# A change to a kernel

A Trainium2 kernel in raw Bass. Each change is traced through the code before it is run; then its result is given, and at the end why.

## The inputs

From the reference program:

~~~python
D_MODEL = 1024
BATCH = 1
SEQ = 256
DEPTH = 1
MIX_WIDTH = D_MODEL
CONV_CH = MIX_WIDTH // 2
RWKV_CH = MIX_WIDTH - CONV_CH
RWKV_HEAD = 64
RWKV_HEADS = RWKV_CH // RWKV_HEAD
CONV_WIDTH = 31
LORA_W = 64
LORA_A = 64
LORA_G = 128
RWKV_PROJ = 3 * RWKV_CH + LORA_W + LORA_A + LORA_G
IN_PROJ = 2 * CONV_CH + RWKV_PROJ
RWKV_SPLITS = [RWKV_CH, 2 * RWKV_CH, 3 * RWKV_CH, 3 * RWKV_CH + LORA_W, 3 * RWKV_CH + LORA_W + LORA_A]
PEER_HEADS = 8
PEER_NKEYS = 128
PEER_EXPERTS = PEER_NKEYS * PEER_NKEYS
PEER_DQ = 256
PEER_TOPK = 16
PEER_CHUNK = 128
RMS_EPS = 1e-6
LN_EPS = 1e-5
GN_EPS = 64e-5
F32 = jnp.float32
HEAD_DIM = 128
DSA_HEADS = 4
MOBA_HEADS = 4
IDX_HEADS = 8
IDX_DIM = 64
DSA_TOPK_MAX = 256
MOBA_BLOCK = 256
MOBA_TOPK = 3
D_FF = -(-8 * D_MODEL // 768) * 256
ROPE_THETA = 10000.0
EPS = 1e-6
NEG = -1e30
DSA_Q_BLOCK = 128
MOBA_Q_BLOCK = 32
DSA_W = DSA_HEADS * HEAD_DIM
MOBA_W = MOBA_HEADS * HEAD_DIM
IN_W = sum(IN_SIZES)
N_MOD = 6
def setup_inputs(seed=0):
    out = dict(first_inputs(seed))
    for name, value in second_inputs(seed + 1).items():
        if name != "x":
            out[name + "_2"] = value
    return out
def setup_inputs(seed=0):
    import zlib
    import numpy as np
    out = dict(_drawn_inputs(seed))
    spreads = {}
    factors = {'norm_mix_g': 4.509,
     'conv_dw_b': 5.268,
     'conv_ln_w': 6.759,
     'conv_ln_b': 6.914,
     'rwkv_w2': 2.905,
     'rwkv_a0': 4.147,
     'rwkv_k_k': 3.416,
     'rwkv_k_a': 3.591,
     'rwkv_gn_w': 7.424,
     'rwkv_gn_b': 7.369,
     'norm_ffn_g': 8.0,
     'g_mix_norm_2': 5.077,
     'g_ffn_norm_2': 4.07,
     'g_q_dsa_2': 8.0,
     'g_k_dsa_2': 8.0,
     'g_q_moba_2': 8.0,
     'g_k_moba_2': 8.0}
    for name, (base, spread) in spreads.items():
        noise = np.random.default_rng([zlib.crc32(name.encode()), seed]).standard_normal(out[name].shape)
        drawn = base * np.exp(spread * noise) if base else spread * noise
        out[name] = __import__('jax').numpy.asarray(drawn.astype(out[name].dtype))
    for name, factor in factors.items():
        out[name] = (out[name] * factor).astype(out[name].dtype)
    return out
~~~

## The kernel

This version passes the check below. Parts that the changes do not touch are left out, as marked.

~~~python
from contextlib import ExitStack
import numpy as np
import concourse.bass as bass
from concourse import mybir
ALU = mybir.AluOpType
ACT = mybir.ActivationFunctionType
F32 = mybir.dt.float32
U32 = mybir.dt.uint32
F32R = mybir.dt.float32r
AX_X = mybir.AxisListType.X
P = 128
D = 1024
KT = D // P
# ... lines 14 to 21 left out
HEADS, NKEYS, TOPK = 8, 128, 16
# ... lines 23 to 30 left out
RING = 4
SLOT = KT * 512
GRING = 8
VECS = [("ada_b", 48), ("norm_mix_g", 8), ("conv_dw_w", TAPS * CT), ("conv_dw_b", CT), ("conv_ln_w", CT),
        ("conv_ln_b", CT), ("rwkv_mu", NPROJ), ("rwkv_w0", CT), ("rwkv_a0", CT), ("rwkv_k_k", CT),
        ("rwkv_k_a", CT), ("rwkv_r_k", CT), ("rwkv_gn_w", CT), ("rwkv_gn_b", CT), ("norm_ffn_g", 8),
        ("final_g", 8), ("c", 8), ("c_2", 8), ("b_mod_2", 48), ("g_mix_norm_2", 8), ("g_ffn_norm_2", 8),
        ("g_q_dsa_2", 1), ("g_k_dsa_2", 1), ("g_q_moba_2", 1), ("g_k_moba_2", 1)]
VCOL, _n = {}, 0
for _name, _w in VECS:
    VCOL[_name] = _n
    _n += _w
NVEC = _n
CONSTS = [("ident", P), ("ones", P), ("bones", P), ("dS", C), ("oS", C), ("mS", C), ("mI", C), ("dL", C),
          ("oL", C), ("eye", C), ("chunk", T), ("iota", TOPK)]
CCOL, _n = {}, 0
for _name, _w in CONSTS:
    CCOL[_name] = (_n, _w)
    _n += _w
# ... lines 50 to 57 stand in the diff
NSLOTS = _n
def shape_constants():
    c = np.zeros((P, NCONST), np.float32)
    def put(name, a):
        o, w = CCOL[name]
        c[:, o:o + w] = a
    r = np.arange(P)[:, None] % C
    q = np.arange(C)[None, :]
    same = r // 16 == q // 16
    put("ident", np.eye(P))
    put("ones", 1.0)
# ... lines 69 to 79 left out
    for n, dim in enumerate((HD, 64)):
# ... lines 81 to 95 left out
def build(nc, xT_in, vecs_in, consts_in, slots_in, experts_in, out):
    with ExitStack() as ctx:
# ... lines 98 to 101 left out
        psum = [ctx.enter_context(nc.psum_tensor(f"bank{i}", [P, 512], F32)) for i in range(8)]
# ... lines 103 to 109 left out
        mod1 = sb("mod1", [P, 48])
        mod2 = sb("mod2", [P, 48])
        gain = sb("gain", [P, 4, KT])
        csil = sb("csil", [P, 2, KT])
        rstd = sb("rstd", [P, T])
        epsc = sb("epsc", [P, 4])
        ARENA = 28832
        arena_at = -(-nc.sbuf_base // 32) * 32
        arena = sb("arena", [P, ARENA])
        ring_r = nc.alloc_sbuf_tensor_at("ring_r", [P, RING, SLOT], F32R, offset=ring_at)
        def area(at, *shape, rounded=False):
            n = int(np.prod(shape))
            assert at + n <= ARENA, (at, shape)
            a = arena[:, at:at + n]
            if rounded:
                a = nc.alloc_sbuf_tensor_at(f"rounded{at}", [P, n], F32R, offset=arena_at + 4 * at)[:, :]
            if len(shape) == 1:
                return a
            names = "abcde"[:len(shape)]
            kw = {k: s for k, s in zip(names[1:], shape[1:])}
            return a.rearrange(f"p ({' '.join(names)}) -> p {' '.join(names)}", **kw)
# ... lines 131 to 133 left out
        def vcol(name, j=0, n=1):
            return vec[:, VCOL[name] + j:VCOL[name] + j + n]
# ... lines 136 to 138 left out
        def slot(n, width=512, kts=KT, rounded=False):
            return (ring_r if rounded else ring)[:, n % RING, 0:kts * width].rearrange("p (k n) -> p k n", k=kts)
# ... lines 141 to 144 left out
        def load_slots(eng, first, last):
            for n in range(first, min(last, NSLOTS)):
# ... lines 147 to 149 left out
        def after(name, part=None):
# ... lines 151 to 156 left out
            def __init__(self, eng, s):
                self.eng, self.s, self.n = eng, s, 0
            def __call__(self, ins):
                self.n += 1
                done(self.eng, ins, self.s, self.n)
        seq_v, seq_a, seq_g = sem("seq_v"), sem("seq_a"), sem("seq_g")
        chains = {}
        def chain(key, eng, s):
            if key not in chains:
                chains[key] = Chain(eng, s)
            chains[key].eng = eng
# ... lines 168 to 203 stand in the diff
            g(pool.tensor_tensor(w[:, 0:4], w[:, 0:4], w[:, 4:8], ALU.add))
            g(pool.tensor_tensor(w[:, 0:2], w[:, 0:2], w[:, 2:4], ALU.add))
            g(pool.tensor_tensor(accs[q % 2], w[:, 0, :], w[:, 1, :], ALU.add))
# ... lines 207 to 213 stand in the diff
            ins.then_inc(gv_col, 1)
        def pe_mod(pe, first, last):
            for q in range(first, last):
                pe_mod_row(pe, q)
                if q > first:
                    pe_mod_cols(pe, q - 1)
            pe_mod_cols(pe, last - 1)
        c_ready, in_ready = sem("c_ready"), sem("in_ready")
        with nc.Block() as block:
            @block.sync
            def _(sp):
# ... lines 225 to 228 left out
                load_slots(sp, 2, after("ada"))
            @block.scalar
            def _(act):
                act.wait_ge(in_ready, 48)
                act.activation(csil[:, 0, :], vcol("c", 0, 8), ACT.Silu).then_inc(c_ready, 1)
                act.activation(csil[:, 1, :], vcol("c_2", 0, 8), ACT.Silu).then_inc(c_ready, 1)
                for q in range(4):
                    act_mod_row(act, q)
            @block.tensor
            def _(pe):
                pe.wait_ge(c_ready, 2)
                pe_mod(pe, 0, 4)
            @block.vector
            def _(dve):
                v = chain("v", dve, seq_v)
                for j, e in enumerate((RMS_EPS, LN_EPS, GN_EPS, 1.0)):
# ... lines 245 to 247 left out
                v(dve.tensor_tensor(mod1[:, 0:16], psum[7][:, 0:16], vcol("ada_b", 0, 16), ALU.add))
                v(dve.scalar_tensor_tensor(gain[:, 0, :], mod1[:, 8:16], 1.0, vcol("norm_mix_g", 0, 8), ALU.add, ALU.mult))
# ... lines 250 to 302 left out
        mix_norm = Norm(gain[:, 0, :], mod1[:, 0:8])
# ... lines 304 to 307 left out
        class Split:
            count = xcount = 0
            def __init__(self, pieces, kts, x, at, mm, buffers=6, x_split=None):
# ... lines 311 to 314 left out
                self.hi = area(at, buffers, kts, P, rounded=True)
                at += buffers * kts * P
                if x_split:
                    self.xh, self.xl = x_split
                else:
                    n = x.shape[1]
                    self.xh = area(at, n, T, rounded=True)
                    self.xl = area(at + n * T, n, T, rounded=True)
            def weights(self, i, rounded=False):
                n, width, col, _ = self.pieces[i]
                return slot(n, width, self.kts, rounded)[:, :, col:col + P]
            def act_x_pair(self, act, k):
                act.copy(self.xh[:, k:k + 2], self.x[:, k:k + 2]).then_inc(split_xhi, 1)
# ... lines 328 to 335 left out
            def act_hi(self, act, i):
                if i < len(self.pieces):
# ... lines 338 to 340 left out
                    act.copy(self.hi[:, i % self.buffers], self.weights(i)).then_inc(split_hi, 1)
# ... lines 342 to 373 left out
        SPLIT = 8
        win = Split([(SLOTS["w_in"][0] + s, 512, col, i) for i, (s, col) in enumerate(w_in_tiles[:SPLIT])],
                    KT, uT, 10496, in_mm)
        with nc.Block() as block:
            @block.sync
            def _(sp):
                load_slots(sp, after("ada"), after("ada2"))
            @block.gpsimd
            def _(pool):
                pool.memset(pB[:, :, 0:1], 0.0).then_inc(in_zero, 1)
# ... lines 384 to 390 stand in the diff
                    if i >= 5:
                        pe.wait_ge(in_ev, i - 4)
                    dst = psum[i % 5][:, 0:T]
                    if i < SPLIT:
                        ins = win.pe_products(pe, i, dst)
                    else:
                        n = SLOTS["w_in"][0] + s
                        if col == 0:
                            wait_slot(pe, n)
                        for k in range(KT):
                            ins = pe.matmul(dst, slot(n)[:, k, col:col + P], uT[:, k, :], start=(k == 0), stop=(k == KT - 1))
# ... lines 402 to 411 left out
                for q in range(ROWS, IN_W_IN):
                    pe_mod_sums(pe, q)
            @block.scalar
            def _(act):
                s0 = SLOTS["w_in"][0]
                mix_norm.act(act, win)
                for i in range(22):
# ... lines 419 to 423 left out
                    if i < 4:
                        ins = act.copy(ypad[:, i, TAPS - 1:], src)
                    elif i < 8:
                        ins = act.activation(mixT[:, i - 4, :], src, ACT.Sigmoid)
                    else:
                        ins = act.copy(pB[:, i - 8, 1:], src)
# ... lines 430 to 437 left out
            def _(dve):
# ... lines 439 to 446 left out
                for j in range(TAPS):
                    for ct in range(CT):
                        n = j * CT + ct
                        src, wc = ypad[:, ct, j:j + T], vcol("conv_dw_w", n)
                        if j == 0:
                            dve.wait_ge(in_glu, ct + 1)
                            ins = dve.tensor_scalar(mixT[:, ct, :], src, wc, vcol("conv_dw_b", ct), ALU.mult, ALU.add)
                        else:
                            dve.wait_ge(cv_acc, n - CT + 1)
                            ins = dve.scalar_tensor_tensor(mixT[:, ct, :], src, wc, mixT[:, ct, :], ALU.mult, ALU.add)
# ... lines 457 to 464 left out
                for ct in range(CT):
                    dve.wait_ge(cv_acc, TAPS * CT + ct + 1)
                    v(dve.scalar_tensor_tensor(mixT[:, ct, :], mixT[:, ct, :], vcol("conv_ln_w", ct), var,
                                               ALU.mult, ALU.mult))
                    dve.tensor_scalar(mixT[:, ct, :], mixT[:, ct, :], vcol("conv_ln_b", ct), None,
                                      ALU.add).then_inc(cv_out, 1)
# ... lines 471 to 482 left out
        assert B0 + 18704 <= ARENA - 1024
        def by_chunk(a):
            return a.rearrange("p c (n t) -> p c n t", n=NC)
        rw = {x: sem("rw_" + x) for x in ("zero", "xs", "th", "sg", "lora", "sigw", "a", "g", "L", "D", "sq",
                                          "ss", "nrm", "kap", "bs", "rs", "rk", "bonus", "gout", "ssmax")}
        with nc.Block() as block:
            @block.sync
            def _(sp):
                load_slots(sp, after("ada2"), GV[IN_PREP - 1][1] + 1 + RING)
            @block.gpsimd
            def _(pool):
                g = chain("g", pool, seq_g)
                for b in (BDk, BDb, BDc, BDr, BDv):
                    g(pool.memset(b[0:64, :, :, 1, :], 0.0))
                    g(pool.memset(b[64:128, :, :, 0, :], 0.0))
                pool.memset(dec[:, :, :, 0:1], 1.0).then_inc(rw["zero"], 1)
                pool.wait_ge(rw["xs"], NPROJ)
                for hh in range(2):
# ... lines 501 to 507 stand in the diff
                for i in (12, 13, *range(12)):
                    dve.scalar_tensor_tensor(xs[:, i, :], xs[:, i, :], vcol("rwkv_mu", i), pB[:, i, 1:T + 1],
                                             ALU.mult, ALU.add).then_inc(rw["xs"], 1)
                dve.wait_ge(rw["xs"], NPROJ)
                r, k = xs[:, 0:4, :], xs[:, 4:8, :]
                for ct in range(CT):
                    ins = dve.tensor_scalar(T4[:, ct, :], k[:, ct, :], vcol("rwkv_k_k", ct), None, ALU.mult)
                    v(ins)
                dve.tensor_tensor(bv, T4, T4, ALU.mult).then_inc(rw["sq"], 1)
                dve.wait_ge(rw["sigw"], CT)
                v(dve.tensor_scalar(T2, T0, -float(np.exp(np.float64(-0.5))), None, ALU.mult))
                for ct in range(CT):
                    dve.tensor_tensor_scan(T3[:, ct, :], cst("chunk"), T2[:, ct, :], 0.0, ALU.mult,
                                           ALU.add).then_inc(rw["L"], 1)
                dve.wait_ge(rw["a"], CT)
                dve.wait_ge(rw["L"], CT)
                for ct in range(CT):
                    v(dve.tensor_scalar(T0[:, ct, :], T1[:, ct, :], -1.0, vcol("rwkv_k_a", ct), ALU.add, ALU.mult))
                v(dve.scalar_tensor_tensor(T0, T0, 1.0, k, ALU.add, ALU.mult))
                for ct in range(CT):
                    v(dve.tensor_scalar(T2[:, ct, :], r[:, ct, :], vcol("rwkv_r_k", ct), None, ALU.mult))
# ... lines 529 to 552 left out
            def _(act):
# ... lines 554 to 556 left out
                for ct in range(CT):
                    act.wait_ge(rw["lora"], ct // 2 + 1)
                    col = slice((ct % 2) * T, (ct % 2 + 1) * T)
                    act.activation(T0[:, ct, :], psum[ct // 2][:, col], ACT.Sigmoid,
                                   bias=vcol("rwkv_w0", ct)).then_inc(rw["sigw"], 1)
                    act.activation(T1[:, ct, :], psum[2 + ct // 2][:, col], ACT.Sigmoid,
                                   bias=vcol("rwkv_a0", ct)).then_inc(rw["a"], 1)
                for h in range(2):
                    act.wait_ge(rw["g"], h + 1)
                    act.copy(gate[:, 2 * h:2 * h + 2, :], psum[4 - 4 * h][:, :].rearrange("p (c t) -> p c t", c=2)
# ... lines 567 to 582 left out
                for hh in range(2):
                    s = slice(64 * hh, 64 * hh + 64)
                    act.copy(BDc[s, :, :, hh, :], RH[s, :, :, 0, :])
                    act.copy(BDr[s, :, :, hh, :], RH[s, :, :, 1, :])
                    act.copy(BDb[s, :, :, hh, :], bS[s])
            @block.tensor
            def _(pe):
                n = SLOTS["lora"][0]
                wait_slot(pe, n)
                lora = ring[:, n % RING, :]
                pe.wait_ge(rw["th"], 1)
                pe.wait_ge(rw["sg"], 1)
                def col(ct):
                    return slice((ct % 2) * T, (ct % 2 + 1) * T)
                for ct in range(CT):
                    wc = slice(ct * P, ct * P + P)
                    pe.matmul(psum[ct // 2][:, col(ct)], lora[0:64, wc], th[0:64], start=True, stop=True)
                    ins = pe.matmul(psum[2 + ct // 2][:, col(ct)], lora[64:128, wc], xs[64:128, 12, :], start=True, stop=True)
                    if ct % 2:
                        ins.then_inc(rw["lora"], 1)
                for h in range(2):
                    if h:
                        pe.wait_ge(rw["sigw"], 2)
                    for ct in (2 * h, 2 * h + 1):
                        ins = pe.matmul(psum[4 - 4 * h][:, col(ct)], lora[:, CH + ct * P:CH + ct * P + P], sg,
# ... lines 608 to 614 left out
                for ct in range(CT):
                    ins = pe.matmul(psum[1 + ct // 2][:, col(ct)], bones, bv[:, ct, :], start=True, stop=True)
# ... lines 617 to 621 left out
                for ct in range(CT):
                    ins = pe.matmul(psum[3 + ct // 2][:, col(ct)], bones, T2[:, ct, :], start=True, stop=True)
                    if ct % 2:
                        ins.then_inc(rw["bonus"], 1)
                for q in range(IN_W_IN, IN_PREP):
                    pe_mod_sums(pe, q)
        def bdm(at):
            return area(at, CT, P)
        names = ["Po", "Q", "QT", "N", "RB", "RK", "tb", "tk"]
        mat = {n: bdm(i * 512) for i, n in enumerate(names)}
# ... lines 632 to 644 left out
        class Steps:
            (G1, G3, G2, TV, P2, M2, TB, TK, L1R, L1W, L2R, L2W, L3R, L3W, RN, Q_, QT_, Z_, Q2T, Y_, U_, S_,
             Y) = range(23)
            COUNT = 2 * 23
        S = Steps
        NEEDS = {S.P2: S.G3, S.M2: S.G3, S.L1R: S.M2, S.L1W: S.M2, S.L2R: S.L1W, S.L2W: S.L1W, S.L3R: S.L2W,
                 S.L3W: S.L2W, S.Q_: S.L3W, S.QT_: S.L3W, S.Z_: S.QT_, S.Q2T: S.QT_, S.Y_: S.Q2T, S.RN: S.TV,
                 S.U_: S.Y_, S.S_: S.U_, S.Y: S.U_}
        HALVES = (0, 1)
        with nc.Block() as block:
            @block.sync
            def _(sp):
                load_slots(sp, GV[IN_PREP - 1][1] + 1 + RING, after("mod2"))
            @block.gpsimd
            def _(pool):
                g = chain("g", pool, seq_g)
                for n in names:
                    if n not in ("tb", "tk"):
                        g(pool.memset(mat[n][0:64, :, C:P], 0.0))
                        g(pool.memset(mat[n][64:128, :, 0:C], 0.0))
                for a in (RP[0][:, :, 0, :], WM[0][:, :, 0, :], RP[1][:, :, 1, :], WM[1][:, :, 1, :]):
                    g(pool.memset(a[0:64, :, C:P], 0.0))
                    g(pool.memset(a[64:128, :, 0:C], 0.0))
# ... lines 668 to 681 stand in the diff
                        if need > 0:
                            pe.wait_ge(rc_ev, need)
                        return n % 7
                    def products(k, terms, n=P):
                        for h in HALVES:
                            b = begin(k, h)
                            for j in range(2):
                                for i, (l, r_) in enumerate(terms):
                                    ins = pe.matmul(psum[b][:, j * n:(j + 1) * n], l(2 * h + j), r_(2 * h + j),
# ... lines 691 to 697 stand in the diff
                            for j in range(2):
                                ins = pe.transpose(psum[b][:, j * P:(j + 1) * P], src(2 * h + j), ident)
                            ins.then_inc(rc_mm, 1)
                    def both(a):
                        return lambda ct: a[:, ct].rearrange("p a x -> p (a x)")
                    def part(a, i):
                        return lambda ct: a[:, ct, i, :]
                    def bd(a):
                        return lambda ct: a[:, ct, c].rearrange("p h t -> p (h t)")
                    def m(name):
                        return lambda ct: mat[name][:, ct, :]
# ... lines 709 to 718 left out
                    for old, (k, kw) in enumerate(((S.L1R, S.L1W), (S.L2R, S.L2W))):
                        products(k, [(part(WM[old], 1), both(RP[old]))], 2 * P)
                        products(kw, [(part(RP[old], 1), both(WM[old]))], 2 * P)
                    products(S.L3R, [(part(WM[0], 1), part(RP[0], 0))])
                    products(S.L3W, [(part(RP[0], 1), part(WM[0], 0))])
                    products(S.RN, [(bd(BDc), lambda ct: Ss[:, ct, :]), (m("N"), lambda ct: Vs[:, ct, :])], C)
                    products(S.Q_, [(part(WM[1], 0), m("Po"))])
                    products(S.QT_, [(m("Po"), part(WM[1], 0))])
                    products(S.Z_, [(m("QT"), part(RP[1], 0))])
                    products(S.Q2T, [(m("Q"), m("QT"))])
                    products(S.Y_, [(m("Po"), part(RP[0], 0))])
                    products(S.U_, [(part(RP[1], 0), lambda ct: Rn[:, ct, :])], C)
# ... lines 731 to 736 stand in the diff
                        ins = pe.transpose(psum[c][:, ct * P:(ct + 1) * P], Ybd[:, c, ct, :], ident)
                    ins.then_inc(rc_mm, 1)
            @block.vector
            def _(dve):
                v = chain("v", dve, seq_v)
                dve.wait_ge(rc_zero, 1)
                halves = [0]
                H = (slice(0, 64), slice(64, 128))
                for c in range(NC):
                    base = c * S.COUNT
# ... lines 747 to 757 left out
                    def copy(k, dst):
                        for h in HALVES:
                            last(dve.tensor_copy(dst[:, tiles(h)], two(begin(k, h))))
# ... lines 761 to 793 left out
                    copy(S.P2, RP[0][:, :, 1, :])
                    copy(S.M2, WM[0][:, :, 1, :])
                    copy(S.TB, mat["tb"])
                    copy(S.TK, mat["tk"])
                    for k, a, old in ((S.L1R, RP, 0), (S.L1W, WM, 0), (S.L2R, RP, 1), (S.L2W, WM, 1)):
                        for h in HALVES:
                            b = psum[begin(k, h)][:, :].rearrange("p (c a x) -> p c a x", c=2, a=2)
                            dve.tensor_copy(a[1 - old][:, tiles(h), 1, :], b[:, :, 1, :])
                            last(dve.tensor_tensor(a[1 - old][:, tiles(h), 0, :], a[old][:, tiles(h), 0, :],
                                                   b[:, :, 0, :], ALU.add))
                    combine(S.L3R, RP[1][:, :, 0, :], RP[0][:, :, 0, :], ALU.add)
                    combine(S.L3W, WM[1][:, :, 0, :], WM[0][:, :, 0, :], ALU.add)
                    for h in HALVES:
                        last(dve.tensor_scalar(Rn[:, tiles(h)], two(begin(S.RN, h), C), -1.0, None, ALU.mult))
                    copy(S.Q_, mat["Q"])
                    copy(S.QT_, mat["QT"])
                    combine(S.Z_, RP[0][:, :, 0, :], RP[1][:, :, 0, :], ALU.subtract)
                    copy(S.Q2T, mat["Po"])
                    combine(S.Y_, RP[1][:, :, 0, :], RP[0][:, :, 0, :], ALU.add)
                    for h in HALVES:
                        last(dve.tensor_copy(Us[:, tiles(h)], two(begin(S.U_, h), C)))
                    banks = [begin(S.S_, h) for h in HALVES]
                    ybanks = [begin(S.Y, h) for h in HALVES]
                    for h in HALVES:
                        dve.tensor_tensor(Ss[:, tiles(h)], Ss[:, tiles(h)], two(banks[h], C), ALU.add).then_inc(rc_sum, 1)
# ... lines 819 to 828 left out
                v(dve.tensor_reduce(mu, flat(yn), AX_X, ALU.add))
# ... lines 830 to 832 left out
                v(dve.tensor_reduce(vr, flat(sq), AX_X, ALU.add))
                v(dve.tensor_scalar(vr, vr, 1.0 / C, GN_EPS, ALU.mult, ALU.add))
# ... lines 835 to 842 left out
                    dve.wait_ge(rc_mm, NC * S.COUNT + c + 1)
                    y = psum[c][:, :].rearrange("p (c x) -> p c x", c=CT)
                    for h in range(2):
                        ins = dve.tensor_copy(yT[H[h], :, c * C:c * C + C], y[H[h], :, h * C:h * C + C])
                    last(ins)
                dve.wait_ge(rc_ev, NC * (S.COUNT + 2))
                for ct in range(CT):
                    v(dve.tensor_scalar(yT[:, ct, :], yT[:, ct, :], vcol("rwkv_gn_w", ct), vcol("rwkv_gn_b", ct),
                                        ALU.mult, ALU.add))
                v(dve.tensor_tensor(yT, yT, bv, ALU.add))
# ... lines 853 to 860 stand in the diff
                act.wait_ge(rc_var, 1)
                act.activation(st[:, 2], st[:, 1], ACT.Sqrt).then_inc(rc_sd, 1)
        def residual_block(tag, name, tiles, rhs, gates, load, at, width=512, kts=KT, buffers=6, x_split=None,
                           squares=True):
            mm, ev = sem(tag + "_mm"), sem(tag + "_ev")
            s0 = SLOTS[name][0]
            sp3 = Split([(s0 + s, width, col, i) for i, (s, col) in enumerate(tiles)], kts, rhs, at, mm, buffers,
                        x_split)
            with nc.Block() as block:
                @block.sync
# ... lines 871 to 891 left out
                def _(dve):
# ... lines 893 to 897 left out
                    for i, (s, _) in enumerate(tiles):
                        sp3.dve_lo(dve, i + LEAD)
                        dve.wait_ge(mm, i + 1)
                        dve.scalar_tensor_tensor(xT[:, i, :], psum[i][:, 0:T], gates[:, i:i + 1], xT[:, i, :],
                                                 ALU.mult, ALU.add).then_inc(ev, 1)
# ... lines 903 to 905 left out
        residual_block("o1", "w_out", eight, mixT, mod1[:, 16:24], (after("mod2"), after("w_out")), 0)
        ffn_norm = Norm(gain[:, 1, :], mod1[:, 24:32])
        NHP = 2 * HEADS
# ... lines 909 to 911 left out
        wq = Split([(SLOTS["w_q"][0] + i // 4, 512, (i % 4) * P, i) for i in range(NHP)], KT, uT, 6144, wq_mm)
        with nc.Block() as block:
            @block.sync
            def _(sp):
                load_slots(sp, after("w_out"), after("w_q"))
# ... lines 917 to 935 left out
            def _(act):
                ffn_norm.act(act, wq)
                for tt in range(TT):
                    for h in range(2):
                        act.wait_ge(ut_mm, 2 * tt + h + 1)
                        act.copy(utok[:, tt, 512 * h:512 * h + 512], psum[4 + 2 * tt + h][:, :])
                s0 = SLOTS["w_q"][0]
                for i in range(NHP):
# ... lines 944 to 947 left out
                    act.copy(qT[:, i, :], psum[i % 4][:, 0:T]).then_inc(wq_ev, 1)
# ... lines 949 to 952 left out
        keys = area(17000, NHP, NKEYS)
# ... lines 954 to 966 left out
        with nc.Block() as block:
            @block.sync
            def _(sp):
                load_slots(sp, after("w_q"), after("mod2b"))
            @block.tensor
            def _(pe):
                pe.wait_ge(keys_out, 1)
                for g in range(2 * CT):
                    if g >= 5:
                        pe.wait_ge(sc_used, g - 4)
                    tt = g // 4
                    for j in range(4):
                        hp = 4 * (g % 4) + j
# ... lines 980 to 992 stand in the diff
                count = [0]
                def lanes(ops, n):
                    for op in ops:
                        for j in range(n):
                            if op is not ops[0]:
                                dve.wait_ge(tk_ready, count[0] - n + 1)
                            op(j).then_inc(tk_ready, 1)
                            count[0] += 1
                    dve.wait_ge(tk_ready, count[0])
                def top16(src, wrk, vals, inds, n):
# ... lines 1003 to 1007 left out
                for tt in range(TT):
# ... lines 1009 to 1015 left out
                    v(dve.tensor_tensor(cand.rearrange("p h (a b) -> p h a b", a=TOPK),
                                        top[:, tt, 0::2, :].unsqueeze(3).to_broadcast(bc),
                                        top[:, tt, 1::2, :].unsqueeze(2).to_broadcast(bc), ALU.add))
# ... lines 1019 to 1022 left out
                    for half, (op, by) in enumerate(((ALU.logical_shift_right, 4), (ALU.bitwise_and, 15))):
                        v(dve.tensor_scalar(half_u, posu[:, tt], by, None, op))
                        v(dve.tensor_copy(half_f, half_u))
                        v(dve.tensor_tensor(hot, half_f.unsqueeze(3).to_broadcast(bc),
                                            cst("iota").unsqueeze(1).unsqueeze(1).to_broadcast(bc), ALU.is_equal))
                        v(dve.tensor_tensor(hot, hot, topi[:, tt, half::2, :].unsqueeze(2).to_broadcast(bc), ALU.mult))
                        v(dve.tensor_reduce(pick[:, half], hot, AX_X, ALU.add))
                    v(dve.scalar_tensor_tensor(pick[:, 0], pick[:, 0], float(NKEYS), pick[:, 1], ALU.mult, ALU.add))
                    v(dve.tensor_copy(expert[:, tt].rearrange("p (h k) -> p h k", h=HEADS), pick[:, 0]))
                    dve.wait_ge(tk_exp, tt + 1)
                    v(dve.tensor_reduce(den[:, tt], prob[:, tt], AX_X, ALU.add))
                    v(dve.reciprocal(den[:, tt], den[:, tt]))
# ... lines 1035 to 1041 stand in the diff
                n = SLOTS["keys"][0]
                wait_slot(act, n)
# ... lines 1044 to 1049 stand in the diff
        HALF = GRING
        BODY = 2 * HALF
        DIAGS = 4
        rows = area(10752, GRING, 2 * D)
        ROWS_AT = 10752
        prob2 = area(0, TT, NSEL)
        expert2 = area(256, TT, NSEL).bitcast(U32)
        stage = area(512, 2, HALF).bitcast(U32)
        pstage = area(528, BODY)
        hdot = area(544, BODY)
        hgel = area(560, BODY)
# ... lines 1061 to 1064 left out
        assert ROWS_AT + GRING * 2 * D <= ARENA and ROWS_AT >= 6144 + TT * D
# ... lines 1066 to 1075 left out
        with nc.Block() as block:
# ... lines 1077 to 1094 left out
            def _(dve):
# ... lines 1096 to 1103 left out
                for tt in range(TT):
                    with dve.Fori(0, LOOPS) as i:
# ... lines 1106 to 1108 left out
                        for q in range(BODY):
                            dve.wait_ge(row_loaded[q % GRING], i * 32 + (tt * LOOPS * 32 + 16 * (q // GRING + 1)))
                            dve.tensor_tensor_reduce(dump, rows[:, q % GRING, 0:D], utok[:, tt, :], 1.0, 0.0,
                                                     ALU.mult, ALU.add, hdot[:, q:q + 1]).then_inc(dotted, 1)
# ... lines 1113 to 1138 left out
        with nc.Block() as block:
            @block.scalar
            def _(act):
                for tt in range(TT):
                    for h in range(2):
                        act.copy(ptok[:, tt, 512 * h:512 * h + 512], psum[2 * tt + h][:, :]).then_inc(px_ev, 1)
# ... lines 1145 to 1157 left out
            def _(dve):
                for k in range(KT):
                    dve.wait_ge(px_mm, k // 2 + 1)
                    dve.scalar_tensor_tensor(xT[:, k, :], psum[4 + k // 2][:, (k % 2) * T:(k % 2 + 1) * T],
                                             mod1[:, 40 + k:41 + k], xT[:, k, :], ALU.mult, ALU.add).then_inc(px_out, 1)
        with nc.Block() as block:
# ... lines 1164 to 1170 left out
            def _(dve):
                dve.wait_ge(nm_rstd, 2 * norms[0] + 2)
                for k in range(KT):
                    dve.scalar_tensor_tensor(xT[:, k, :], xT[:, k, :], vcol("final_g", k), rstd[:],
# ... lines 1175 to 1179 left out
        mix2_norm = Norm(gain[:, 2, :], mod2[:, 0:8])
# ... lines 1181 to 1187 left out
        def item(kind, s, col, dst, func=ACT.Copy, scale=1.0):
            return kind, s, col, dst, func, scale
# ... lines 1190 to 1200 left out
        i2_feat = [n for n, it in enumerate(items) if it[0] == "feat"]
        wi2 = Split([(SLOTS["w_in2"][0] + items[n][1], 512, items[n][2], n) for n in i2_feat], KT, uT, 11552, i2_mm)
        with nc.Block() as block:
            @block.sync
            def _(sp):
                load_slots(sp, after("mod2b"), after("w_in2"))
            @block.tensor
            def _(pe):
                s0 = SLOTS["w_in2"][0]
                for n, (kind, s, col, *_) in enumerate(items):
# ... lines 1211 to 1214 left out
                    bank, w = psum[n % 8], slot(s0 + s)
# ... lines 1216 to 1218 left out
                    for half in range(2 if kind == "key" else 1):
                        for k in range(KT):
                            if kind == "key":
                                o, l, r = bank[64 * half:64 * half + 64, 0:T], w[:, k, 0:64], uT[:, k, :]
                            elif kind == "token":
                                o, l, r = bank[:, :], uT[:, k, col * P:(col + 1) * P], w[:, k, :]
                            else:
                                o, l, r = bank[:, 0:HEADS], uT[:, k, col * P:(col + 1) * P], w[:, k, 64:64 + HEADS]
# ... lines 1227 to 1229 left out
            def _(act):
                s0 = SLOTS["w_in2"][0]
                mix2_norm.act(act, wi2)
                for n, (kind, s, col, dst, func, scale) in enumerate(items):
# ... lines 1234 to 1245 left out
        rope = slot(SLOTS["rope"][0], P, 32).rearrange("p k n -> p (k n)")
# ... lines 1247 to 1255 left out
        def pe_gate(pe, n):
# ... lines 1257 to 1259 left out
            for k in range(KT):
                ins = pe.matmul(psum[4 + n % 4][:, 0:T], slot(SLOTS["gates"][0] + n // 4)[:, k, (n % 4) * P:(n % 4 + 1) * P],
                                uT[:, k, :], start=(k == 0), stop=(k == KT - 1))
            ins.then_inc(gt_mm, 1)
        def act_gates(act, first, last):
            for n in range(first, last):
# ... lines 1266 to 1269 left out
        with nc.Block() as block:
# ... lines 1271 to 1312 left out
            def _(dve):
                wait_slot(dve, SLOTS["rope"][0])
                v = chain("v", dve, seq_v)
                def rotate(g, x, n, which, base):
# ... lines 1317 to 1320 left out
                    v(dve.tensor_tensor(t, ps, sin[which].unsqueeze(1).to_broadcast(s), ALU.mult))
                    dve.sem_inc(hr[base], 1)
                    v(dve.tensor_tensor(x, x, cos[which].unsqueeze(1).to_broadcast(s), ALU.mult))
                    dve.tensor_tensor(x, x, t, ALU.add).then_inc(hr["fin"], 1)
# ... lines 1325 to 1327 left out
                for i in range(8):
                    dve.wait_ge(hr["rec"], i + 1)
                    for j in (2 * i, 2 * i + 1):
                        dve.scalar_tensor_tensor(qk[:, j, :], qk[:, j, :], vcol(gains2[j // 4]), rs[:, j, :],
# ... lines 1332 to 1341 left out
        with nc.Block() as block:
# ... lines 1343 to 1364 left out
            def _(dve):
                for n in range(TT * HEADS):
# ... lines 1367 to 1372 left out
                    dve.scalar_tensor_tensor(dst, relu[:, n % 4, 0:width[tt]], wi[:, tt, h:h + 1], prev,
                                             ALU.mult, ALU.add).then_inc(ix_acc, 1)
# ... lines 1375 to 1391 left out
                for tt in range(TT):
                    w = slice(0, width[tt])
                    v(dve.tensor_scalar(maskd[:, tt, w], left[:, tt, w], TAKEN / 2, NEG, ALU.is_gt, ALU.mult))
                    v(dve.tensor_tensor(maskd[:, tt, w], maskd[:, tt, w], causal[:, tt, w], ALU.add))
# ... lines 1396 to 1399 left out
        at = {x: sem("at_" + x) for x in ("s", "sm", "max", "exp", "rec", "p", "t", "pT", "o", "oT")}
# ... lines 1401 to 1403 left out
        with nc.Block() as block:
# ... lines 1405 to 1408 left out
            def _(pe):
                def scores(n):
                    b, h, tt, w = what(n)
                    if n >= 4:
                        pe.wait_ge(at["sm"], n - 3)
                    pe.matmul(psum[n % 4][:, 0:w], qk[:, 8 * b + h, tt * P:(tt + 1) * P], qk[:, 8 * b + 4 + h, 0:w],
                              start=True, stop=True).then_inc(at["s"], 1)
                def flips(n):
                    b, h, tt, w = what(n)
                    pe.wait_ge(at["p"], n + 1)
                    if n >= 2:
                        pe.wait_ge(at["pT"], n - 1)
# ... lines 1421 to 1423 left out
                    ins.then_inc(at["t"], 1)
                def values(n):
                    b, h, tt, w = what(n)
                    pe.wait_ge(at["pT"], n + 1)
                    if n >= 2:
                        pe.wait_ge(at["oT"], n - 1)
# ... lines 1430 to 1432 left out
                    ins.then_inc(at["o"], 1)
# ... lines 1434 to 1441 left out
            def _(dve):
                for n in range(NI + 1):
                    if n < NI:
                        b, h, tt, w = what(n)
                        dve.wait_ge(at["s"], n + 1)
                        if n >= 4:
                            dve.wait_ge(at["t"], n - 3)
                        mask = (causal if b else maskd)[:, tt, 0:w]
                        dve.scalar_tensor_tensor(sm[:, n % 4, 0:w], psum[n % 4][:, 0:w], HD ** -0.5, mask,
                                                 ALU.mult, ALU.add).then_inc(at["sm"], 1)
                        dve.wait_ge(at["sm"], n + 1)
                        dve.tensor_reduce(nmax[:, n:n + 1], sm[:, n % 4, 0:w], AX_X, ALU.max,
                                          negate=True).then_inc(at["max"], 1)
                    if n:
                        m, w = n - 1, what(n - 1)[3]
                        dve.wait_ge(at["exp"], m + 1)
                        dve.reciprocal(rsm[:, m:m + 1], psm[:, m:m + 1]).then_inc(at["rec"], 1)
                        dve.wait_ge(at["rec"], m + 1)
                        dve.tensor_scalar(sm[:, m % 4, 0:w], sm[:, m % 4, 0:w], rsm[:, m:m + 1], None,
                                          ALU.mult).then_inc(at["p"], 1)
                dve.sem_inc(slot_used[SLOTS["rope"][0] % RING], 1)
            @block.scalar
            def _(act):
                for n in range(NI + 3):
                    if n < NI:
                        b, h, tt, w = what(n)
                        act.wait_ge(at["max"], n + 1)
                        act.activation(sm[:, n % 4, 0:w], sm[:, n % 4, 0:w], ACT.Exp, bias=nmax[:, n:n + 1],
                                       accum_out=psm[:, n:n + 1]).then_inc(at["exp"], 1)
                    if 2 <= n < NI + 2:
                        m, w = n - 2, what(n - 2)[3]
                        act.wait_ge(at["t"], m + 1)
                        if m >= 2:
                            act.wait_ge(at["o"], m - 1)
                        act.copy(pT[:, m % 2, 0:w], psum[4 + m % 2][:, 0:w]).then_inc(at["pT"], 1)
                    if n >= 3:
                        b, h, tt, w = what(n - 3)
                        act.wait_ge(at["o"], n - 2)
                        act.copy(mixT[:, 4 * b + h, tt * P:(tt + 1) * P], psum[6 + (n - 3) % 2][:, 0:P]).then_inc(at["oT"], 1)
# ... lines 1481 to 1484 left out
        with nc.Block() as block:
# ... lines 1486 to 1500 left out
            def _(dve):
                s0 = SLOTS["w_br"][0]
                wbr.dve_start(dve)
                for n in range(16):
# ... lines 1505 to 1513 left out
                    if b:
                        dve.wait_ge(br_ev, n + 1)
                        dve.tensor_tensor(merged[:, m, :], merged[:, m, :], dst, ALU.add).then_inc(br_t, 1)
        residual_block("o2", "w_out2", eight, merged, mod2[:, 16:24], (after("w_br"), after("w_out2")), 0)
        ffn2_norm = Norm(gain[:, 3, :], mod2[:, 24:32])
# ... lines 1519 to 1524 left out
        with nc.Block() as block:
# ... lines 1526 to 1539 left out
            def _(act):
                ffn2_norm.act(act, wgu)
                for m in range(4 * NGU):
# ... lines 1543 to 1547 left out
                    elif s:
                        n = 2 * (s - 1) + j - 2
                        act.wait_ge(gu_ev, n + 1)
                        act.copy(ffh[:, n, :], ff[:, n, :]).then_inc(ff_hi, 1)
                for n in (FT - 2, FT - 1):
                    act.wait_ge(gu_ev, n + 1)
                    act.copy(ffh[:, n, :], ff[:, n, :]).then_inc(ff_hi, 1)
# ... lines 1555 to 1574 left out
        residual_block("dn", "w_down", [(i, 0) for i in range(8)], ff, mod2[:, 40:48],
# ... lines 1576 to 1582 left out
def kernel(**inputs):
# ... lines 1584 to 1593 left out
    def fill(name, a, width=512):
        s0, n = SLOTS[name]
        for s in range(n):
            tiles(s0 + s, a[:, s * width:(s + 1) * width])
    fill("ada", w["ada_w"][0])
    fill("ada2", w["ada_w"][0][:, 2048:])
    fill("ada3", w["ada_w"][0][:, 3072:])
    fill("w_in", w["w_in"][0][:, :2560])
    wi = w["w_in"][0][:, 2560:]
    tiles(SLOTS["w_in"][0] + 5, np.concatenate([wi, np.zeros((D, 256), np.float32)], axis=1))
    s = SLOTS["lora"][0]
    slots[s, 0:64, 0:CH] = w["rwkv_w2"][0]
# ... lines 1606 to 1612 stand in the diff
    wi = w["w_in_2"][0]
    s = SLOTS["w_in2"][0]
    for j in range(4):
        tiles(s + j, wi[:, j * 512:(j + 1) * 512])
    tiles(s + 4, np.concatenate([wi[:, 2048:2120], np.zeros((D, 440), np.float32)], axis=1))
    for j in range(5):
        tiles(s + 5 + j, wi[:, 2120 + j * 512:2120 + (j + 1) * 512])
    fill("gates", wi[:, 2120 + 5 * 512:])
    consts, rope = shape_constants()
    slots[SLOTS["rope"][0]] = rope
    tiles(SLOTS["w_br"][0], w["w_br_dsa_2"][0])
    tiles(SLOTS["w_br"][0] + 1, w["w_br_moba_2"][0])
    fill("w_out2", w["w_out_2"][0])
# ... lines 1626 to 1629 left out
    fill("w_down", w["w_down_2"][0], P)
# ... lines 1631 to 1641 left out
~~~

## The check

Each version is built for the chip and then run in the instruction-level simulator with its race detector on. The run must end, and the outputs must be finite and agree with the reference within bounds. A version can fail by a data race, a semaphore race, a deadlock, NaN or inf, wrong values, a read of memory that it has not written, or a refusal by the build. The simulator fills memory that was never written with NaN and refuses most reads of bytes that still belong to an earlier tile.

## Change 1, to the kernel above

~~~diff
--- before.py
+++ after.py
@@ -50,8 +50,8 @@
 NCONST = _n
 SLOTS = {}
 _n = 0
-for _name, _w in [("ada", 4), ("w_in", 6), ("ada2", 2), ("lora", 1), ("ada3", 6), ("mod2", 4), ("w_out", 2), ("w_q", 4),
-                  ("keys", 1), ("mod2b", 8),
+for _name, _w in [("ada", 4), ("w_in", 6), ("ada2", 2), ("lora", 1), ("ada3", 6), ("mod2", 3), ("w_out", 2), ("w_q", 4),
+                  ("keys", 1), ("mod2b", 9),
                   ("w_in2", 10), ("rope", 1), ("gates", 2), ("w_br", 2), ("w_out2", 2), ("w_gu", 11), ("w_down", 8)]:
     SLOTS[_name] = (_n, _w)
     _n += _w
@@ -168,36 +168,40 @@
             return chains[key]
         GV = [(0, SLOTS[n][0] + i) for n in ("ada", "ada2", "ada3") for i in range(SLOTS[n][1])]
         GV += [(1, SLOTS[n][0] + i) for n in ("mod2", "mod2b") for i in range(SLOTS[n][1])]
-        ROWS, IN_W_IN, IN_PREP, IN_RECURRENCE = 4, 6, 9, 16
+        ROWS, IN_W_IN, IN_PREP, IN_RECURRENCE, IN_TOPK = 4, 6, 8, 15, 19
         accs = [area(ARENA - 1024 + 512 * i, 512) for i in range(2)]
         gv_row, gv_out, gv_col, gv_acc = sem("gv_row"), sem("gv_out"), sem("gv_col"), sem("gv_acc")
-        mrow = area(ARENA - 512, 512)
+        mrow = area(ARENA - 1536, 512)
+        def pe_row(q):
+            return q if q < ROWS else q - IN_RECURRENCE + ROWS
         def pe_mod_row(pe, q):
             which, n = GV[q]
+            r = pe_row(q)
             wait_slot(pe, n)
-            if q >= 2:
-                pe.wait_ge(gv_out, q - 1)
+            if r >= 2:
+                pe.wait_ge(gv_out, r - 1)
             for k in range(KT):
-                ins = pe.matmul(psum[5 + q % 2][0:1, :], csil[:, which, k:k + 1], slot(n)[:, k, :],
+                ins = pe.matmul(psum[5 + r % 2][0:1, :], csil[:, which, k:k + 1], slot(n)[:, k, :],
                                 start=(k == 0), stop=(k == KT - 1))
             ins.then_inc(gv_row, 1)
         def pe_mod_cols(pe, q):
-            pe.wait_ge(gv_out, q + 1)
+            pe.wait_ge(gv_out, pe_row(q) + 1)
             for m in range(4):
-                col = 4 * (q % 12) + m
+                col = 4 * q + m
                 ins = pe.matmul(psum[7][:, col:col + 1], mrow[0:1, m * P:(m + 1) * P], ones[0:1, 0:1],
                                 start=True, stop=True)
             ins.then_inc(gv_col, 1)
         def act_mod_row(act, q):
-            act.wait_ge(gv_row, q + 1)
+            r = pe_row(q)
+            act.wait_ge(gv_row, r + 1)
             act.sem_inc(slot_used[GV[q][1] % RING], 1)
             if q:
                 act.wait_ge(gv_col, q)
-            act.copy(mrow[0:1, :], psum[5 + q % 2][0:1, :]).then_inc(gv_out, 1)
-        def pool_mod(pool, g, q):
+            act.copy(mrow[0:1, :], psum[5 + r % 2][0:1, :]).then_inc(gv_out, 1)
+        def pool_mod(pool, g, q, first):
             which, n = GV[q]
             wait_slot(pool, n)
-            if q >= ROWS + 2:
+            if q >= first + 2:
                 pool.wait_ge(gv_col, q - 1)
             w = slot(n)
             g(pool.tensor_tensor(w, w, csil[:, which, :].unsqueeze(2).to_broadcast([P, KT, 512]), ALU.mult))
@@ -207,7 +211,7 @@
             pool.sem_inc(gv_acc, 1)
             pool.sem_inc(slot_used[n % RING], 1)
         def pe_mod_sums(pe, q):
-            pe.wait_ge(gv_acc, q - ROWS + 1)
+            pe.wait_ge(gv_acc, q + 1 - (ROWS if q < IN_RECURRENCE else ROWS + IN_TOPK - IN_RECURRENCE))
             for m in range(4):
                 ins = pe.matmul(psum[7][:, 4 * q + m:4 * q + m + 1], accs[q % 2][:, m * P:(m + 1) * P], ones[:, 0:1],
                                 start=True, stop=True)
@@ -384,7 +388,7 @@
                 pool.memset(ypad[:, :, 0:TAPS - 1], 0.0).then_inc(in_zero, 1)
                 g = chain("g", pool, seq_g)
                 for q in range(ROWS, IN_W_IN):
-                    pool_mod(pool, g, q)
+                    pool_mod(pool, g, q, ROWS)
             @block.tensor
             def _(pe):
                 for i, (s, col) in enumerate(w_in_tiles):
@@ -501,7 +505,7 @@
                     s = slice(64 * hh, 64 * hh + 64)
                     g(pool.tensor_copy(BDv[s, :, :, hh, :], by_chunk(xs[s, 8:12, :])))
                 for q in range(IN_W_IN, IN_PREP):
-                    pool_mod(pool, g, q)
+                    pool_mod(pool, g, q, IN_W_IN)
             @block.vector
             def _(dve):
                 v = chain("v", dve, seq_v)
@@ -668,14 +672,14 @@
                 g(pool.memset(Ybd, 0.0))
                 pool.memset(Ss, 0.0).then_inc(rc_zero, 1)
                 for q in range(IN_PREP, IN_RECURRENCE):
-                    pool_mod(pool, g, q)
+                    pool_mod(pool, g, q, IN_PREP)
             @block.tensor
             def _(pe):
                 pe.wait_ge(rc_zero, 1)
                 sums = iter(range(IN_PREP, IN_RECURRENCE))
                 for c in range(NC):
                     base = c * S.COUNT
-                    fillers = (S.U_,) if c == 0 else (S.L3W, S.U_)
+                    fillers = (S.QT_, S.U_)
                     def begin(k, h):
                         n = base + 2 * k + h
                         need = max(n - 6, base + 2 * NEEDS[k] + h + 1 if k in NEEDS else 0, 0)
@@ -691,7 +695,9 @@
                                                     start=(i == 0), stop=(i == len(terms) - 1))
                             ins.then_inc(rc_mm, 1)
                         if k in fillers:
-                            pe_mod_sums(pe, next(sums))
+                            for q in sums:
+                                pe_mod_sums(pe, q)
+                                break
                     def flip(k, src):
                         for h in HALVES:
                             b = begin(k, h)
@@ -731,6 +737,8 @@
                     products(S.S_, [(m("tb"), lambda ct: Us[:, ct, :]), (m("tk"), lambda ct: Vs[:, ct, :])], C)
                     products(S.Y, [(bd(BDr), lambda ct: Ss[:, ct, :]), (m("RB"), lambda ct: Us[:, ct, :]),
                                    (m("RK"), lambda ct: Vs[:, ct, :])], C)
+                for q in sums:
+                    pe_mod_sums(pe, q)
                 for c in range(NC):
                     pe.wait_ge(rc_ev, NC * S.COUNT + c + 1)
                     for ct in range(CT):
@@ -853,8 +861,8 @@
                 v(dve.tensor_tensor(mixT[:, 4:8, :], yT, gate, ALU.mult))
                 dve.wait_ge(gv_col, IN_RECURRENCE)
                 v(dve.tensor_tensor(mod1[:, 16:48], psum[7][:, 16:48], vcol("ada_b", 16, 32), ALU.add))
-                v(dve.tensor_tensor(mod2[:, 0:16], psum[7][:, 48:64], vcol("b_mod_2", 0, 16), ALU.add))
-                for j, (m, at, g) in enumerate(((mod1, 32, "norm_ffn_g"), (mod2, 8, "g_mix_norm_2"))):
+                v(dve.tensor_tensor(mod2[:, 0:12], psum[7][:, 48:60], vcol("b_mod_2", 0, 12), ALU.add))
+                for j, (m, at, g) in enumerate(((mod1, 32, "norm_ffn_g"),)):
                     v(dve.scalar_tensor_tensor(gain[:, 1 + j, :], m[:, at:at + 8], 1.0, vcol(g, 0, 8), ALU.add, ALU.mult))
             @block.scalar
             def _(act):
@@ -980,13 +988,15 @@
                         ins = pe.matmul(psum[g % 5][:, j * P:(j + 1) * P], qT[:, hp, tt * P:(tt + 1) * P],
                                         keys[:, hp, :], start=True, stop=True)
                     ins.then_inc(sc_mm, 1)
-                for q in range(IN_RECURRENCE, 24):
+                    if g == 4:
+                        pe_mod(pe, IN_RECURRENCE, IN_TOPK)
+                for q in range(IN_TOPK, 24):
                     pe_mod_sums(pe, q)
             @block.gpsimd
             def _(pool):
                 g = chain("g", pool, seq_g)
-                for q in range(IN_RECURRENCE, 24):
-                    pool_mod(pool, g, q)
+                for q in range(IN_TOPK, 24):
+                    pool_mod(pool, g, q, IN_TOPK)
             @block.vector
             def _(dve):
                 v = chain("v", dve, seq_v)
@@ -1035,7 +1045,8 @@
                     v(dve.tensor_tensor(prob[:, tt], prob[:, tt], den[:, tt].unsqueeze(2).to_broadcast([P, HEADS, TOPK]),
                                         ALU.mult))
                 dve.wait_ge(gv_col, 24)
-                v(dve.tensor_tensor(mod2[:, 16:48], psum[7][:, 64:96], vcol("b_mod_2", 16, 32), ALU.add))
+                v(dve.tensor_tensor(mod2[:, 12:48], psum[7][:, 60:96], vcol("b_mod_2", 12, 36), ALU.add))
+                v(dve.scalar_tensor_tensor(gain[:, 2, :], mod2[:, 8:16], 1.0, vcol("g_mix_norm_2", 0, 8), ALU.add, ALU.mult))
                 v(dve.scalar_tensor_tensor(gain[:, 3, :], mod2[:, 32:40], 1.0, vcol("g_ffn_norm_2", 0, 8), ALU.add, ALU.mult))
             @block.scalar
             def _(act):
@@ -1044,6 +1055,8 @@
                 act.copy(keys, slot(n, NKEYS, NHP)).then_inc(keys_out, 1)
                 act.wait_ge(keys_out, 1)
                 act.sem_inc(slot_used[n % RING], 1)
+                for q in range(IN_RECURRENCE, IN_TOPK):
+                    act_mod_row(act, q)
                 for tt in range(TT):
                     act.wait_ge(tk_best, tt + 1)
                     act.activation(prob[:, tt], best0[:, tt], ACT.Exp).then_inc(tk_exp, 1)
@@ -1606,7 +1619,7 @@
     slots[s, 64:128, 0:CH] = w["rwkv_a2"][0]
     slots[s, :, CH:2 * CH] = w["rwkv_g2"][0]
     fill("mod2", w["w_mod_2"][0])
-    fill("mod2b", w["w_mod_2"][0][:, 2048:])
+    fill("mod2b", w["w_mod_2"][0][:, 512 * 3:])
     fill("w_out", w["w_out"][0])
     fill("w_q", w["peer_w_q"][0])
     slots[SLOTS["keys"][0], :, 0:2048] = w["peer_sub_keys"][0].reshape(16, NKEYS, P).transpose(2, 0, 1).reshape(P, -1)
~~~

### Trace

1. The hunks, in order.
 - `SLOTS`: `mod2` 4 to 3, `mod2b` 8 to 9.
 - Constants and helpers: `IN_PREP` 8, `IN_RECURRENCE` 15, new `IN_TOPK` 19. `mrow` moves to `ARENA - 1536`. `pe_row`, banks 5 and 6, the column in bank 7, and the counts on `gv_row` and `gv_out` change.
 - `pool_mod` takes `first`; `pe_mod_sums` gets a new `gv_acc` count.
 - The w_in, prep and recurrence blocks pass a `first`; the recurrence fillers become `QT_` and `U_`, with an exhaustible iterator and a tail loop.
 - The end of the recurrence evacuates 12 columns of mod2 and builds gain 1 only.
 - The top-k block: PE rows after `g == 4`, pool from 19, DVE evacuates 36 columns and builds gain 2, ScalarE runs four `act_mod_row`.
 - Host: `mod2b` is filled from column 1536.

2. Slot table. ada 0-3, w_in 4-9, ada2 10-11, lora 12, ada3 13-18, mod2 19-21, w_out 22-23, w_q 24-27, keys 28, mod2b 29-37, w_in2 38 as before. `GV` has 4+2+6+3+9 = 24 entries: q=12..14 are slots 19-21 and q=15..23 are slots 29-37. The host fill gives mod2b 6144-1536 = 4608 = 9*512 columns, so the weights continue exactly.

3. Can a load wait on a slot released only in a later block?
 - Prep loads up to `GV[7][1] + 1 + RING` = 19, so the last is slot 18, reusing 14, which q=7 releases in prep.
 - Of the slots that the recurrence loads, 19-21 reuse 15-17, which are q=8..10 in that block.
 - w_out 22-23 reuses 18-19 (q=11, 12). w_q 24-27 reuses 20-23.
 - Slots 28-37 reuse 24-33. Slot 32 needs keys (28), released by ScalarE before its row loop. Slots 33-36 need 29-32, released by `act_mod_row`; slot 37 needs 33, released by the pool at q=19.
 Each slot is released once by `slot_used`. The bodies of `load_slots` and `after` are left out; their calls show consecutive ranges. No cycle here.

4. Counters before top-k. First block: q=0..3 give `gv_row`=4, `gv_out`=4, `gv_col`=4. Sums q=4..14 give `gv_acc`=11 and `gv_col`=15. In `pe_mod_sums`, q=4 waits for 1, q=8 for 5 (q=4..7 made 4), q=14 for 11. All match.

5. Recurrence fillers. Does the iterator run dry with an exception, or leave a sum out? There are 7 sums, 8..14. C=64 and T=256 make four chunks with two fillers each. Chunk 0 takes 8 and 9, chunk 1 takes 10 and 11, chunk 2 takes 12 and 13, chunk 3 takes 14 at `QT_` and nothing at `U_`. `for q in sums: ... break` replaces `next(sums)`, so an empty iterator is silent. The tail loop is empty.
 For blocking: the pool runs q=8 and 9 without a column wait, then q=10 waits `gv_col` 9, which PE gives after q=8's sum. PE's sum waits only for the pool's accumulation, and the pool needs no later PE products. Banks are `n % 7` for the recurrence and 7 for sums, so they do not meet.

6. Lost waits in `pool_mod`. With `first`, the first two rows of each block skip `gv_col`. Could q=6 overwrite `accs[0]` while q=4's sum reads it? That sum is PE work in the w_in block, q=6 is in prep. The kernel crosses block ends by a join: the recurrence's first `begin` calls have `need` 0 and overwrite banks used in prep. Within the same block, q=10 waits 9, covering q=8's read of `accs[0]`. In top-k q=21 waits 20, which is q=19's sum on `accs[1]`; q=23 waits 22, covering q=21. Closed.

7. Top-k row path by hand.
 - q=15: r=4, PE waits slot 29 and `gv_out` 3, writes bank 5, `gv_row`=5. ScalarE waits `gv_row` 5 and `gv_col` 15 (already met), copies, `gv_out`=5.
 - q=16: r=5, PE waits `gv_out` 4, writes bank 6, `gv_row`=6; then `pe_mod_cols(15)` waits `gv_out` 5, writes columns 60-63, `gv_col`=16. ScalarE waits `gv_col` 16 before overwriting `mrow`.
 - q=17: r=6 waits `gv_out` 5, so bank 5 has been read. q=18: r=7 waits 6, bank 6 has been read. The last `pe_mod_cols(18)` waits 8, giving `gv_col`=19.
 - Sums q=19 wait `gv_acc` 20-8 = 12, the first new pool row on top of 11. q=23 waits 16, and `gv_col` ends at 24.
 One engine raises each of these counters.

8. Does the insertion deadlock? PE reaches it after g=0..4, none of which waits `sc_used`. ScalarE releases keys, then runs the four rows before any `tk_best` wait, so it needs only PE. PE needs only ScalarE and the loader. DVE's first half has its four score groups already. After the rows, g=5 waits for DVE's use of g=0. No loop.

9. Bank collisions. The Trainium skill's PSUM page says that two engines on one bank and quadrant at once raise an error, whatever the addresses. Scores use banks 0-4, rows 5 and 6, columns 7. Alternating rows leave ScalarE on one of 5 and 6 while PE writes the other. DVE touches bank 7 only after `gv_col` 24. Each column matmul has start and stop set; the same page says a first-matmul flag clears bits and not data, so earlier columns survive.

10. Survival of columns. The w_q block writes token transposes to `psum[4 + 2*tt + h]`, up to bank 7, and o1 uses `psum[i]` too. Columns 48-59 must be out before: DVE takes them with `psum[7][:, 48:60]` after `gv_col` 15. Columns 60-95 are all made later, in top-k. mod2 0:12 and 12:48 cover 48 columns; `gain[:, 2, :]` reads mod2 8:16 after both, through chain `v`, and its consumer `mix2_norm` comes later. The one-entry loop has a trailing comma, so it is a tuple of one triple and j=0 still writes gain 1.

11. `mrow`, words 27296-27808. In the old place it lay on `accs[1]` (28320-28832), now written by the pool in the same block, so moving it is needed. Is 27296 free in top-k? `keys` ends at 17000+2048 = 19048; the other work areas are in left-out lines, so an overlap cannot be tested. Written by ScalarE on partition 0 and read there by PE, it is never read unwritten. The first block's use precedes any arena tenant. Operands stay legal: ScalarE reads PSUM, PE reads SBUF, the pool touches no PSUM.

12. Weighing. Counters, slots, banks and columns all close. The riskiest new access is `act.copy(mrow...)` beside the top-k work; its ordering is closed by `act.wait_ge(gv_col, q)` and `pe.wait_ge(gv_out, pe_row(q) + 1)`, while its place among hidden areas remains the only open risk. The forecast is a pass.

Verdict before the run: it passes the check (chance of passing: 80 in 100).

### Result

The version passed the check.

## Why change 1 passed

A near version read memory that it had not written, or went out of bounds:

~~~text
RuntimeError: Attempt to read data for sbuf tensor mod2 (id: 13) accessed memory that's partially uninitialized
~~~

From that version to this one:

~~~diff
--- before.py
+++ after.py
@@ -863,5 +863,5 @@
                 v(dve.tensor_tensor(mod1[:, 16:48], psum[7][:, 16:48], vcol("ada_b", 16, 32), ALU.add))
                 v(dve.tensor_tensor(mod2[:, 0:12], psum[7][:, 48:60], vcol("b_mod_2", 0, 12), ALU.add))
-                for j, (m, at, g) in enumerate(((mod1, 32, "norm_ffn_g"), (mod2, 8, "g_mix_norm_2"))):
+                for j, (m, at, g) in enumerate(((mod1, 32, "norm_ffn_g"),)):
                     v(dve.scalar_tensor_tensor(gain[:, 1 + j, :], m[:, at:at + 8], 1.0, vcol(g, 0, 8), ALU.add, ALU.mult))
             @block.scalar
@@ -1047,4 +1047,5 @@
                 dve.wait_ge(gv_col, 24)
                 v(dve.tensor_tensor(mod2[:, 12:48], psum[7][:, 60:96], vcol("b_mod_2", 12, 36), ALU.add))
+                v(dve.scalar_tensor_tensor(gain[:, 2, :], mod2[:, 8:16], 1.0, vcol("g_mix_norm_2", 0, 8), ALU.add, ALU.mult))
                 v(dve.scalar_tensor_tensor(gain[:, 3, :], mod2[:, 32:40], 1.0, vcol("g_ffn_norm_2", 0, 8), ALU.add, ALU.mult))
             @block.scalar
~~~

The easiest place to break was the split evacuation of `mod2`. With `IN_RECURRENCE` at 15, only q=12..14 of mod2 are in bank 7 when the recurrence block ends, so `psum[7][:, 48:60]` fills `mod2[:, 0:12]` and no more. The gain for `g_mix_norm_2` reads `m[:, at:at + 8]` with `at` = 8, that is `mod2[:, 8:16]`; columns 12 to 15 come from q=15, which runs later, in the top-k block.

The version keeps this right by reducing the loop to `((mod1, 32, "norm_ffn_g"),)` and building `gain[:, 2, :]` after `dve.wait_ge(gv_col, 24)` and the write of `mod2[:, 12:48]`. Both instructions go through chain `v`, and `mix2_norm`, which takes `gain[:, 2, :]`, is built afterwards.

The near version still had `(mod2, 8, "g_mix_norm_2")` in the early loop. Its message names a read of tensor `mod2` as "partially uninitialized": four of the eight columns were written and four were not. The deciding rule is the checker's: memory never written may not be read by a VectorE instruction like this `scalar_tensor_tensor`. On a chip the early gain would take stale bytes for those four columns; not run.

The moved row path also holds: `pe_row` maps 15..18 to 4..7, continuing the four counts that `gv_row` and `gv_out` already have.

The trace in hindsight. The forecast was right. Step 10 decided it: it put the gain 2 read of `mod2` 8:16 after both writes, the very order the near version lacked, though it did not name `mod2` columns 12 to 15 as the ones that an earlier read would miss. Recounted: `gv_acc` 11 before top-k, 12 awaited at q=19; `gv_col` 15 then 19 then 24; slots 29-32 for the rows; fillers 2, 2, 2, 1 over four chunks. Step 11 left open whether `mrow` at 27296 overlaps an area declared in left-out lines; the pass settles that no such overlap broke this run. Step 3 rested on the unseen bodies of `load_slots` and `after`, so its load ranges per block are not confirmed (the printed `min(last, NSLOTS)` hints that `after` may reach past the end of a name's slots), and step 6 rested on a join at block ends.

To carry over. When a change moves part of a tensor's production to a later block, check every read of that tensor in the earlier block against the exact columns written so far, and move any derived value that spans the split.
